# A change to a kernel

A Trainium2 kernel in Tile. Each change is traced through the code before it is run; then its result is given, and at the end why.

## The inputs

From the reference program:

~~~python
D_MODEL = 1024
BATCH = 1
SEQ = 512
DEPTH = 2
HEAD_DIM = 64
FOX_HEADS = 8
NSA_HEADS = 8
NSA_KV_HEADS = 2
NSA_GROUP = NSA_HEADS // NSA_KV_HEADS
CMP_BLOCK = 32
CMP_STRIDE = 16
CMP_HIDDEN = 4 * HEAD_DIM
SEL_BLOCK = 64
SEL_TOPK = 16
WINDOW = 512
Q_BLOCK = 128
ROPE_THETA = 500000.0
ROPE_DIM = HEAD_DIM // 4
D_FF = 4 * D_MODEL
RMS_EPS = 1e-6
FORGET_BIAS_INIT = 3.0
FORCE_SCORE = 1e6
NEG_BIG = -1e30
FOX_W = FOX_HEADS * HEAD_DIM
NSA_W = NSA_HEADS * HEAD_DIM
KV_W = NSA_KV_HEADS * HEAD_DIM
SPLITS = (FOX_W, FOX_W, FOX_W, FOX_HEADS, NSA_W, 6 * KV_W, 3 * NSA_HEADS, D_MODEL, D_MODEL)
D_IN = sum(SPLITS)
kernel_name = 'hybrid_fox_nsa_block'
_drawn_inputs = setup_inputs
def setup_inputs(seed: int = 0) -> dict:
    key = jax.random.key(seed)
    ks = jax.random.split(key, 17)
    f32 = jnp.float32
    nrm = lambda k, shape, fan_in: jax.random.normal(k, shape, f32) * fan_in ** -0.5
    return {
        'x': jax.random.normal(ks[0], (BATCH, SEQ, D_MODEL), f32),
        'norm_mix': 1.0 + 0.02 * jax.random.normal(ks[1], (DEPTH, D_MODEL), f32),
        'w_in': nrm(ks[2], (DEPTH, D_MODEL, D_IN), D_MODEL),
        'b_forget': FORGET_BIAS_INIT + 0.1 * jax.random.normal(ks[3], (DEPTH, FOX_HEADS), f32),
        'cmp_pos': 0.02 * jax.random.normal(ks[4], (DEPTH, 2, CMP_BLOCK, HEAD_DIM), f32),
        'cmp_w1': nrm(ks[5], (DEPTH, 2, CMP_BLOCK * HEAD_DIM, CMP_HIDDEN), CMP_BLOCK * HEAD_DIM),
        'cmp_b1': 0.02 * jax.random.normal(ks[6], (DEPTH, 2, CMP_HIDDEN), f32),
        'cmp_w2': nrm(ks[7], (DEPTH, 2, CMP_HIDDEN, HEAD_DIM), CMP_HIDDEN),
        'cmp_b2': 0.02 * jax.random.normal(ks[8], (DEPTH, 2, HEAD_DIM), f32),
        'w_o_fox': nrm(ks[9], (DEPTH, FOX_W, D_MODEL), FOX_W),
        'w_o_nsa': nrm(ks[10], (DEPTH, NSA_W, D_MODEL), NSA_W),
        'w_out': nrm(ks[11], (DEPTH, D_MODEL, D_MODEL), D_MODEL),
        'norm_mlp': 1.0 + 0.02 * jax.random.normal(ks[12], (DEPTH, D_MODEL), f32),
        'w_up': nrm(ks[13], (DEPTH, D_MODEL, D_FF), D_MODEL),
        'w_down': 0.5 * nrm(ks[14], (DEPTH, D_FF, D_MODEL), D_FF),
        'norm_final': 1.0 + 0.02 * jax.random.normal(ks[15], (D_MODEL,), f32),
    }
def setup_inputs(seed=0):
    import zlib
    import numpy as np
    out = dict(_drawn_inputs(seed))
    spreads = {}
    factors = {'norm_mix': 6.233,
     'b_forget': 3.511,
     'cmp_pos': 8.0,
     'cmp_b1': 8.0,
     'cmp_b2': 7.141,
     'norm_mlp': 3.565,
     'norm_final': 2.855}
    for name, (base, spread) in spreads.items():
        noise = np.random.default_rng([zlib.crc32(name.encode()), seed]).standard_normal(out[name].shape)
        drawn = base * np.exp(spread * noise) if base else spread * noise
        out[name] = __import__('jax').numpy.asarray(drawn.astype(out[name].dtype))
    for name, factor in factors.items():
        out[name] = (out[name] * factor).astype(out[name].dtype)
    return out
~~~

## The kernel

This version passes the check below. Parts that the changes do not touch are left out, as marked.

~~~python
from collections import deque
from contextlib import ExitStack
import numpy as np
import concourse.bacc as bacc
import concourse.bass as bass
import concourse.tile as tile
from concourse import mybir
from concourse.bass_utils import run_bass_kernel_spmd
F32 = mybir.dt.float32
F32R = mybir.dt.float32r
AF = mybir.ActivationFunctionType
OP = mybir.AluOpType
# ... lines 13 to 15 left out
T = 512
KT = D // 128
NB = T // 128
# ... lines 19 to 66 left out
def layout(a):
    d = {}
    d["xT"] = np.ascontiguousarray(a["x"].reshape(T, D).T.reshape(KT, 128, T))
    wb, wva, wg2, wo, wout, wup, wdn, wds, w1, small = ([] for _ in range(10))
# ... lines 71 to 111 left out
        small.append(np.concatenate([s[n] for n in COLS], axis=1))
# ... lines 113 to 121 left out
    cq, sq = rope_tables(np.arange(T))
    d["rope"] = np.ascontiguousarray(np.stack([cq, sq], axis=1))
    return d
def run(*gens):
    for g in gens:
        for _ in g:
            pass
class Body:
# ... lines 130 to 133 left out
        self.sb = P("sb", 1)
        self.ps = P("ps", 2, space=bass.MemoryType.PSUM)
        self.dp = P("dp", 1, space=bass.MemoryType.DRAM)
    BUFS = dict(raw=2, wh=2, wl=2, uh=8, ul=8, oh=8, ol=8, va=4, kd=2, q2=3, vn=1, e=2, t2=12, tmp=3,
                hl=1, r=1, crs=2, sx=3, small=1, cc=1, s4=6, big=1, kcz=1, g4=2)
    def t(self, tag, shape, dt=F32, name=None):
        return self.sb.tile(shape, dt, name=name or tag, tag=tag, bufs=self.BUFS[tag])
    def p(self, tag):
        return self.ps.tile([128, 512], F32, name="ps_" + tag, tag=tag, bufs=2)
# ... lines 143 to 149 left out
    def convert(self):
        nc = self.nc
        if not self.loaded:
            self.fetch()
        if not self.loaded:
            return
        raw, src, n = self.loaded.popleft()
        if self.spots:
            h, lo = self.spots.popleft()
        else:
            h = self.t("wh", [128, 1024], F32R)
            lo = self.t("wl", [128, 1024], F32R)
        nc.scalar.copy(h[:, :n], raw[:, :n])
        nc.vector.tensor_tensor(lo[:, :n], raw[:, :n], h[:, :n].bitcast(F32), op=OP.subtract)
        self.split.append((h, lo, src, n))
        self.fetch()
    def weights(self, src, n=1024):
        if not self.split:
            self.convert()
        h, lo, s, m = self.split.popleft()
# ... lines 170 to 174 left out
    spots = ()
    raws = deque()
    def gemm(self, ps, w, k0, xs, ks=8, start=True, stop=True):
        h, lo = w
# ... lines 179 to 190 left out
    def block(self, src, xs, done, tag="mm"):
        w = self.weights(src)
        ps = self.p(tag)
        yield from self.gemm(ps, w, 0, xs)
        done(ps)
    def make_u(self, x, g, k):
        nc = self.nc
        h = self.t("uh", [128, T], F32R)
        lo = self.t("ul", [128, T], F32R)
        nc.scalar.activation(h, x, AF.Copy, scale=g[:, k:k + 1])
        nc.vector.scalar_tensor_tensor(lo, x, g[:, k:k + 1], h.bitcast(F32), op0=OP.mult, op1=OP.subtract)
        return h, lo
    def sumsq(self, x, acc, last=False):
        nc = self.nc
        n = x.shape[-1]
        s = self.t("tmp", [128, T], name="sq")[:, :n]
        nc.scalar.activation(s, x, AF.Square)
        if not acc:
            self.sums = 0
            return [s]
        if last == "apart":
            return acc + [s]
        self.sums += 1
        if self.sums == 6:
            self.table(AF.Sqrt, s)
        o = acc[0]
        nc.vector.tensor_tensor(o, o, s, op=OP.add)
        return [o]
    def table(self, f, after):
        self.nc.scalar.activation(self.t("s4", [128, 1], name="warm"), after[:, :1], f)
    def rstd(self, acc, tags=("O", "O"), wait=iter(()), exp=True, copy=True):
        nc = self.nc
        n = acc[0].shape[-1] // 128
        ps = self.p(tags[0])
# ... lines 225 to 238 left out
        for _ in range(2):
            next(wait, None)
        ps = self.p(tags[1])[:, :128 * n]
# ... lines 242 to 246 left out
        R = self.t("r", [128, T], name="R")[:, :128 * n]
        nc.scalar.copy(R, ps)
        return R, rc
    def token_proj(self, srcs, n, banks, u):
        mm = self.nc.tensor.matmul
        for c in range(4):
            first = len(srcs[c]) == 2
            parts = []
            for j in range(2):
                if len(u) <= 2 * c + j:
                    self.first_u(u, 2 * c + j)
                if first:
                    h, lo = self.weights(srcs[c][j], n)
                    parts.append((h[:, :n], lo[:, :n]))
            if not first:
                h, lo = self.weights(srcs[c][0], 2 * n)
# ... lines 263 to 265 left out
            for j in range(2):
                uh, ul = u[2 * c + j]
                h, lo = parts[j]
                first, last = c == 0 and j == 0, c == 3 and j == 1
# ... lines 270 to 290 left out
    def hilo(self, x, scale):
        nc = self.nc
        hl = self.t("hl", [128, 2, T], F32R)
# ... lines 294 to 296 left out
    def k_pair(self, x, fox=None):
        hl = self.hilo(x, 1.0)
        kd = self.t("kd", [128, 2, 2, T], F32R)
        for e in range(2):
            for f in range(2):
                self.nc.sync.dma_start(kd[f * 64:(f + 1) * 64, e].bitcast(F32),
                                         hl[e * 64:(e + 1) * 64].bitcast(F32))
            if fox is not None:
# ... lines 305 to 307 left out
    def q_pair(self, x, fox=False):
        hl = self.hilo(x, 0.125)
        q2 = self.t("q2", [128, 2, T], F32R)
        for e in range(2):
            for f in range(2):
                self.nc.sync.dma_start(q2[f * 64:(f + 1) * 64, e].bitcast(F32),
                                         hl[e * 64:(e + 1) * 64, f].bitcast(F32))
# ... lines 315 to 317 left out
        for e in range(2):
# ... lines 319 to 321 left out
            self.nc.sync.dma_start(t[:64].bitcast(F32), hl[e * 64:(e + 1) * 64, 0].bitcast(F32))
            qx.append(t)
        return q2, qx
    def scores(self, u):
# ... lines 326 to 330 left out
        for i in range(NB):
            n = 128 * (i + 1)
            w = max(n, 256)
            ps = self.p("S")
# ... lines 335 to 341 left out
            nc.vector.tensor_tensor_reduce(e, ps[:, :n], self.mask[:, T - n:], -1.0, BIG, OP.add, OP.min, mx)
            nc.scalar.activation(e, e, AF.Exp, bias=mx, scale=-1.0, accum_out=sm[:, i:i + 1])
# ... lines 344 to 349 left out
        for i in range(NB):
            e = u["E"][i]
            if "gate" in u:
                nc.vector.tensor_scalar(e, e, r[:, i:i + 1], None, op0=OP.mult)
            else:
                nc.scalar.activation(e, e, AF.Copy, scale=r[:, i:i + 1])
    def transposes(self, u):
# ... lines 357 to 359 left out
        for g in range(3):
            ps = self.p("PT")
            if g < 2:
                todo = [(i, g) for i in range(g, NB)]
            else:
                todo = [(3, 3), (2, 2), (3, 2)]
            for j, (i, b) in enumerate(todo):
                nc.tensor.transpose(ps[:, j * 128:(j + 1) * 128], E[i][:, b * 128:(b + 1) * 128], self.ident)
            n = 128 * len(todo)
            h = self.t("t2", [128, T], F32R, name="pth")
            lo = self.t("t2", [128, T], F32R, name="ptl")
            nc.scalar.copy(h[:, :n], ps[:, :n])
            nc.vector.tensor_sub(lo[:, :n], ps[:, :n], h[:, :n].bitcast(F32))
            u["pt"].append((h, lo))
            yield
    def values(self, u):
        nc = self.nc
        if u.get("first", True):
            u["O"][0] = self.p("O")
        O = u["O"][0]
        first = u.get("first", True)
        pt = u["pt"]
        last = u.get("last", True)
        todo = [(0, 0, 0, 512), (1, 1, 0, 384), (2, 2, 128, 256), (3, 2, 0, 128)]
        for b, g, o, n in todo:
            v = u["v"](b)
            for f in range(2):
                nc.tensor.matmul(O[:, T - n:], v, pt[g][f][:, o:o + n],
                                 start=first and b == 0 and f == 0, stop=last and b == 3 and f == 1)
            yield
        if "after" in u:
            u["after"]()
    def out_half(self, O, o, e):
        nc = self.nc
        t = self.t("tmp", [128, T])
        s, f = slice(64 * e, 64 * e + 64), slice(64 * (1 - e), 64 * (1 - e) + 64)
        nc.scalar.copy(t[s], O[f])
        nc.vector.tensor_add(o[s], O[s], t[s])
    def out_pair(self, o):
        nc = self.nc
        h = self.t("oh", [128, T], F32R)
        lo = self.t("ol", [128, T], F32R)
        nc.scalar.copy(h, o)
        nc.vector.tensor_sub(lo, o, h.bitcast(F32))
        return h, lo
    def attend(self, units, fill, rate):
        n = len(units)
        owed = 0.0
        for t in range(n + 2):
            gens = []
            if t < n:
                while not units[t]["ready"]():
                    next(fill)
# ... lines 413 to 415 left out
            if t >= 2:
                gens.append(self.values(units[t - 2]))
            while gens:
                for g in list(gens):
                    try:
                        next(g)
                    except StopIteration:
                        gens.remove(g)
                owed += rate
                while owed >= 1.0:
                    owed -= 1.0
                    next(fill, None)
        run(fill)
    def compress(self, kc, vc, small, l):
        nc, a = self.nc, self.a
        A = []
        for x, pos in ((kc, "pos_k"), (vc, "pos_v")):
            t = [self.t("t2", [128, 8, 2, 32], name="ca") for _ in range(2)]
            v = x.rearrange("p (n j r) -> p r j n", j=8, r=2)
            for half in range(2):
                nc.vector.memset(t[half][:, :, 1, 31], 0.0)
                o = OFF[pos] + 8 * half
                nc.vector.tensor_copy(t[half][:, :, 0, 31], small[:, o:o + 8])
                for h in range(2):
                    for r in range(2):
                        copy = nc.scalar.copy if half else nc.vector.tensor_copy
                        copy(t[half][r * 64:(r + 1) * 64, :, h, :31], v[h * 64:(h + 1) * 64, r, :, half:half + 31])
                yield
            A.append(t)
        hp = self.p("O")
        loaded = deque()
# ... lines 447 to 453 left out
        for c in range(0, 8, 2):
# ... lines 455 to 458 left out
            w = [loaded.popleft() for _ in range(4)]
            for j in (3, 2, 1, 0):
                jj = 2 * c + j
                for i in (1, 0):
                    nc.tensor.matmul(hp[64 * i:64 * i + 64, :256], A[i][jj // 8][:, jj % 8],
# ... lines 464 to 468 left out
        nc.scalar.copy(h, hp[:, :256])
        pt = self.p("S")
# ... lines 471 to 479 left out
        nc.vector.tensor_scalar(x3, x3, 0.044715, 1.0, op0=OP.mult, op1=OP.add)
        nc.vector.tensor_mul(x3, x3, g)
        nc.scalar.activation(x3, x3, AF.Tanh, scale=float(np.sqrt(2.0 / np.pi)))
        G = self.t("tmp", [128, 4, 64], name="G")
        nc.vector.scalar_tensor_tensor(G, x3, 1.0, g, op0=OP.add, op1=OP.mult)
# ... lines 485 to 491 left out
        ps = self.p("S")
# ... lines 493 to 501 left out
        nc.scalar.activation(k, ps[:, :64], AF.Identity, bias=small[:, OFF["b2k"]:OFF["b2k"] + 1], scale=0.5)
# ... lines 503 to 508 left out
        nc.scalar.copy(self.kcz[:, :, 0, 96:128], k2)
# ... lines 510 to 512 left out
        for hk in range(2):
            nc.vector.scalar_tensor_tensor(v[:, hk], pv[:, hk * 64:hk * 64 + 64], 0.5, b2v, op0=OP.mult, op1=OP.add)
        for k in range(4):
            s = slice(32 * k, 32 * k + 32)
            z = self.vz[s, :, k % 2]
            nc.scalar.copy(z[:, :, :64], v[s])
            nc.vector.tensor_sub(z[:, :, 64:], v[s], z[:, :, :64].bitcast(F32))
    def cmp_probs(self, hk, q2):
        nc = self.nc
        sc = self.p("S")
# ... lines 523 to 528 left out
        nc.scalar.copy(s, sc)
        pt = self.p("PT")
        for b in range(NB):
            sl = slice(b * 128, (b + 1) * 128)
# ... lines 533 to 546 left out
        nc.vector.tensor_reduce(z, x3, AX.X, OP.add)
# ... lines 548 to 553 left out
        pt = self.p("PT")
        for b in range(NB):
            sl = slice(b * 128, (b + 1) * 128)
            nc.tensor.transpose(pt[:, sl], x[:, sl], self.ident)
        self.pc[hk] = []
        for f in range(2):
            c = self.t("t2", [128, T], F32R, name="cp")
            s, o = (slice(64 * e, 64 * e + 64) for e in (f, 1 - f))
            nc.scalar.copy(c[s], pt[s])
# ... lines 563 to 581 left out
    def forget(self, z):
        nc = self.nc
        f = [self.t("s32", [128, 32], name="f") for _ in range(5)]
        e, s, s2, p, m = f
        nc.vector.scalar_tensor_tensor(e, z, -1.0, z, op0=OP.mult, op1=OP.min)
        nc.scalar.activation(e, e, AF.Exp)
        nc.vector.tensor_scalar(s, e, 2.0, None, op0=OP.add)
# ... lines 589 to 591 left out
        nc.vector.tensor_scalar(p, s2, 1.0 / 15, None, op0=OP.mult)
        for c in (13, 11, 9, 7, 5, 3):
            nc.vector.scalar_tensor_tensor(p, p, 1.0 / c, s2, op0=OP.add, op1=OP.mult)
        nc.vector.scalar_tensor_tensor(p, p, 1.0, s, op0=OP.add, op1=OP.mult)
        nc.vector.tensor_scalar(m, z, 0.0, None, op0=OP.min)
        nc.vector.scalar_tensor_tensor(p, p, 2.0, m, op0=OP.mult, op1=OP.subtract)
        ps = self.p("S")
        for b in range(NB):
            lg = p[:, b * 8:(b + 1) * 8]
            s = slice(b * 128, (b + 1) * 128)
# ... lines 602 to 604 left out
        nc.scalar.copy(self.CC[0:8], ps[:8])
        nc.vector.tensor_sub(self.CC[32:40], ps[:8], self.CC[0:8].bitcast(F32))
    BUFS.update(th=1, s32=5, gates=1, z=1)
    def bank(self):
        return self.p(self.turn_tag())
    def turn_tag(self):
        self.turn += 1
        return ("mm", "S", "PT", "O")[self.turn % 4]
    turn = -1
    def order(self, l):
# ... lines 615 to 617 left out
        for c in range(4):
            s = a["wva"][l, c]
# ... lines 620 to 632 left out
                yield wb[14 + m // 2], 1024
        yield from ((wb[24 + m], 1024) for m in range(8))
        yield from ((wo[1][m], 1024) for m in range(4))
        yield from ((flat(a["wout"][l, m]), 1024) for m in range(8))
        yield from ((flat(a["wup"][l, j]), 1024) for j in range(self.PLAIN))
        yield from ((flat(a["wdn"][l, m]), 1024) for m in range(8))
        yield None
        if l + 1 < L:
            yield from ((a["wdt"][m], 1024, "e") for m in range(2))
        else:
            yield from ((flat(a["wde"][m]), 1024, *(("e",) if m < 2 else ())) for m in range(8))
# ... lines 644 to 656 stand in the diff
        run(g)
        small = self.small
        g2 = [self.p(t) for t in ("mm", "mm", "O", "O")]
        g = self.token_proj([[a["wg2"][l, c].rearrange("p j m -> p (j m)")] for c in range(4)], 288, g2, u)
        VF = []
        for b in range(NB):
            v = self.t("va", [128, 8, 128], F32R, name="vf")
            pv = va[b].rearrange("p (h d) -> p h d", h=8)
            nc.scalar.activation(v[:, :, :64], pv, AF.Copy, scale=rc[:, b:b + 1])
            nc.vector.scalar_tensor_tensor(v[:, :, 64:], pv, rc[:, b:b + 1], v[:, :, :64].bitcast(F32),
                                           op0=OP.mult, op1=OP.subtract)
            VF.append(v)
        run(g)
# ... lines 670 to 673 left out
        nc.vector.tensor_scalar(rch, rc, 0.5, None, op0=OP.mult)
        for b in range(NB):
            pv = g2[b][:, :256].rearrange("p (h d) -> p h d", h=4)
            r = rc[:, b:b + 1]
            nc.vector.scalar_tensor_tensor(z[:, b], g2[b][:, 256:264], r, small[:, OFF["bf"]:OFF["bf"] + 8],
                                           op0=OP.mult, op1=OP.add)
            nc.scalar.activation(th[:, b], g2[b][:, 264:288], AF.Tanh, scale=rch[:, b:b + 1])
            nc.scalar.activation(VN[:, b, :, :64], pv, AF.Copy, scale=r)
            nc.vector.scalar_tensor_tensor(VN[:, b, :, 64:], pv, r, VN[:, b, :, :64].bitcast(F32),
                                           op0=OP.mult, op1=OP.subtract)
        self.gates = gt = self.t("gates", [128, NB, 3, 8])
        nc.vector.tensor_scalar(gt, th.rearrange("p b (h c) -> p b c h", c=3), 0.5, 0.5, op0=OP.mult, op1=OP.add)
        for b in range(NB):
            nc.vector.tensor_scalar(gt[:, b, 0], gt[:, b, 0], self.const("rowv")[:, b:b + 1], None, op0=OP.mult)
        self.CRS = self.t("crs", [128, 2, T])
        nc.sync.dma_start(self.CRS, a["rope"])
        for i in range(2):
            nc.vector.tensor_tensor(self.CRS[:, i], self.CRS[:, i], R, op=OP.mult)
        self.forget(z.rearrange("p b h -> p (b h)"))
        st = {}
        def proj(i, key, fn, tag="mm"):
            def done(ps):
                st[key] = fn(ps)
            return self.block(wb[i], u, done, tag)
        def fox_unit(h):
            p, e = divmod(h, 2)
            un = dict(q=lambda: st["qa", p][0][:, e], qx=lambda: st["qa", p][1][e], k=lambda: st["ka", p][:, e], O=[None],
                      ready=lambda: ("qa", p) in st and ("ka", p) in st,
                      v=lambda b: VF[b][:, h])
            def after():
                if e == 0:
                    st["oa", p] = self.t("tmp2", [128, T], name="o")
                self.out_half(un["O"][0], st["oa", p], e)
                if e == 1:
                    st["oa", p] = self.out_pair(st["oa", p])
            un["after"] = after
# ... lines 710 to 715 left out
        def cmp_gen(hk):
            yield from self.cmp_probs(hk, [st.get(("qb", p)) for p in range(4)])
        def fill1():
# ... lines 719 to 722 left out
            rest = chain(fox_proj(2), fox_proj(3), proj(10, "ks", lambda ps: self.k_pair(self.roped(ps))),
                         qproj(0), qproj(1))
            yield from alternate(c, rest)
            yield from proj(11, "kw", lambda ps: self.k_pair(self.roped(ps)))
        self.pc = {}
        run(fox_proj(0, ("PT", "PT")))
        self.attend([fox_unit(h) for h in range(8)], fill1(), self.FOX_FILL)
        MA = [self.t("va", [128, 2, T], name="ma") for _ in range(4)]
        ya = [st["oa", p] for p in range(4)]
        def nsa_units(h):
# ... lines 733 to 735 left out
            def after():
                nc.tensor.matmul(O[0], self.vz[:, hk, r % 2], self.pc[hk][r // 2], start=False, stop=True)
                if e == 0:
                    st["ob", p] = self.t("tmp2", [128, T], name="o")
                self.out_half(O[0], st["ob", p], e)
                if e == 1:
                    st["ob", p] = self.out_pair(st["ob", p])
            q = lambda: st["qb", p][:, e]
            ready = lambda: ("qb", p) in st and "ks" in st
            a_ = dict(ready=ready, q=q, k=lambda: st["ks"][:, hk], O=O, v=lambda b: VN[:, b, hk], last=False,
                      gate=lambda: gt[:, :, 1, h])
            b_ = dict(ready=lambda: hk in self.pc and "kw" in st, q=q, k=lambda: st["kw"][:, hk], O=O, v=lambda b: VN[:, b, 2 + hk], first=False, last=False,
                      gate=lambda: gt[:, :, 2, h], after=after)
            return [a_, b_]
        def half(kind, m, w):
            xs = ya if kind == 0 else yb
            ps = self.p("mm")
            yield from self.gemm(ps, w, 4 * (m % 2), xs, ks=4)
            st["y"] = ps
        def gate_tanh(ps, tag="tmp"):
            s = self.t(tag, [128, T], name="gate")
            nc.vector.tensor_mul(s, ps, R)
            nc.scalar.activation(s, s, AF.Tanh, scale=0.5)
            return s
        def gated(m0):
# ... lines 761 to 763 left out
            for m in (m0, m0 + 1):
                yield from half(0, m, w)
                nc.vector.scalar_tensor_tensor(MA[m // 2][:, m % 2], st["ga", m], 1.0, st["y"],
                                               op0=OP.add, op1=OP.mult)
# ... lines 768 to 783 left out
        def mix():
            y = MA[len(mixed) // 2][:, len(mixed) % 2]
            h = self.t("oh", [128, T], F32R)
            lo = self.t("ol", [128, T], F32R)
            nc.scalar.activation(h, y, AF.Copy, scale=0.5)
            nc.vector.scalar_tensor_tensor(lo, y, 0.5, h.bitcast(F32), op0=OP.mult, op1=OP.subtract)
            mixed.append((h, lo))
        for m in range(8):
            if m % 2 == 0:
                w = self.weights(a["wo"][l, 1, m // 2].rearrange("p i c -> p (i c)"))
            run(half(1, m, w))
            t, y = st["gb", m], MA[m // 2][:, m % 2]
            nc.vector.scalar_tensor_tensor(t, t, 1.0, st["y"], op0=OP.add, op1=OP.mult)
# ... lines 797 to 801 left out
        x = [self.t("t2", [128, T], name="x") for _ in range(KT)]
        for k in range(KT):
            nc.scalar.dma_start(x[k], self.x_src[k])
        acc = []
        gm = self.gain[:, 16 * l + 8:16 * l + 16]
        u = []
        for m in range(8):
            ps = self.bank()
            w = self.weights(a["wout"][l, m].rearrange("p k c -> p (k c)"))
            run(self.gemm(ps, w, 0, mixed))
            nc.vector.tensor_add(x[m], x[m], ps)
            u.append(self.make_u(x[m], gm, m))
            acc = self.sumsq(x[m], acc, m == 7)
        return self.mlp(l, x, u, acc, gm)
    PLAIN = 8
    def mlp(self, l, x, u, acc, gm):
        nc, a = self.nc, self.a
        S = Pairs(self, l, x, gm)
        c4 = lambda: self.t("crs", [128, 2, T], name="c")
# ... lines 821 to 833 stand in the diff
        def act(ps, half):
            c = half[0][:, half[1]]
# ... lines 836 to 842 stand in the diff
            ps = self.bank()
            w = self.weights(a["wup"][l, j].rearrange("p k c -> p (k c)"))
            run(self.gemm(ps, w, 0, u))
            if j % 2 == 0:
                c = c4()
            pend.append((ps, (c, j % 2)))
            if j == 0:
                continue
            if R is None:
                R, _ = self.rstd(acc, (self.turn_tag(), self.turn_tag()))
                prep = S.prepare(R)
            for p in pend:
                act(*p)
            pend = []
            next(prep, None)
            next(prep, None)
        def downs():
            for m in range(8):
                ps = self.bank()
                w = self.weights(a["wdn"][l, m].rearrange("p k c -> p (k c)"))
# ... lines 863 to 868 stand in the diff
            chunks.append(S.chunk(3, 3))
        conv = S.convert(0)
        for i in range(40):
            next(D)
            if i % 5 in (0, 4):
                for _ in range(4):
                    next(prep, None)
            if i == 32:
                S.load(1)
            if i % 5 == 2 and i > 10:
                next(conv, None)
                if i > 20:
# ... lines 881 to 921 stand in the diff
                if m % 4 == 0:
# ... lines 923 to 937 stand in the diff
        n = T // 2
        spots = []
        for _ in range(2):
            t = self.t("kd", [128, 2, 1024], F32R, name="wkd")
            spots.append((t[:, 0], t[:, 1]))
        for tag in ("va", "va", "q2"):
            spots.append(tuple(self.t(tag, [128, 1024], F32R, name="w" + tag) for _ in range(2)))
        t = self.t("vn", [128, 2, 1024], F32R, name="wvn")
        spots.append((t[:, 0], t[:, 1]))
        spots = deque(spots)
        self.spots = spots
        ws = []
        xs = [[(h[:, s], lo[:, s]) for h, lo in acts] for s in (slice(0, n), slice(n, T))]
        def weigh():
            ws.append(self.weights(wdn[len(ws)].rearrange("p k c -> p (k c)")))
        def products(f, m):
            if f == 0 and m:
                weigh()
            ps = self.bank()[:, :n]
            if f == 0 and m == 0:
                weigh()
                yield from self.gemm(ps, ws[0], 0, xs[f][:7], ks=7, stop=False)
                p1 = self.bank()[:, :n]
                weigh()
                yield from self.gemm(p1, ws[1], 0, xs[f][:7], ks=7, stop=False)
                yield from self.gemm(ps, ws[0], 7, xs[f][7:], ks=1, start=False)
                add(f, 0, ps)
                yield from self.gemm(p1, ws[1], 7, xs[f][7:], ks=1, start=False)
                add(f, 1, p1)
            else:
                yield from self.gemm(ps, ws[m], 0, xs[f])
                add(f, m, ps)
        def add(f, m, ps):
            xm = x[m][:, f * n:(f + 1) * n]
            nc.vector.tensor_add(xm, xm, ps)
            acc[f] = self.sumsq(xm, acc[f], m == 7 and ("sum", "apart")[f])
            nc.scalar.activation(xm, xm, AF.Copy, scale=self.gain[:, 32 + m:33 + m])
        def out(f, wait):
            R, _ = self.rstd(acc[f], (self.turn_tag(), self.turn_tag()), wait=wait, exp=False, copy=f == 0)
            for k, w in ((0, 1), (1, 1), (2, 2), (4, 2), (6, 2)):
                y = self.t("t2", [128, 2, n], name="y")[:, :w]
                for j in range(w):
                    eng = nc.gpsimd if f == 0 and k + j in (0, 3, 5, 7) else nc.vector
                    eng.tensor_tensor(y[:, j], x[k + j][:, f * n:(f + 1) * n], R, op=OP.mult)
                nc.sync.dma_start(a["yT"][f, :, k:k + w], y)
        acc = [[], []]
        run(chain(*[products(0, m) for m in (0, 2, 3, 4, 5, 6, 7)]))
        rest = chain(*[products(1, m) for m in range(8)])
        for _ in range(6):
            next(rest)
        out(0, rest)
        run(rest)
# ... lines 990 to 998 left out
    def first_u(self, u, k):
# ... lines 1000 to 1002 left out
        self.acc = self.sumsq(x, self.acc, k == KT - 1)
    def go(self):
# ... lines 1005 to 1011 left out
        ps = self.p("PT")
        for _ in range(self.WARM):
# ... lines 1014 to 1016 left out
        self.xs = [self.dp.tile([128, T], F32, name=f"xs{k}") for k in range(KT)]
        self.x_src = [a["xT"][k] for k in range(KT)]
        self.acc, u = [], []
        self.plan = deque(x for l in range(L) for x in self.order(l))
        self.loaded, self.split = deque(), deque()
        self.raws = deque(("e", "e"))
        for l in range(L):
            u = self.layer(l, u)
            self.x_src = self.xs
class Pairs:
    def __init__(self, body, l, x, gm):
        self.b, self.nc, self.l, self.x, self.gm = body, body.nc, l, x, gm
# ... lines 1029 to 1035 stand in the diff
        up(4)
        for c, gs in ((0, (5, 6, 7, 8)), (1, (9, 10, 11, 12))):
            for g in gs:
                up(g)
            for i in range(4):
                self.src.append((wds[c, 2 * i + 1], wds[c, 2 * i], 4))
        for g in (13, 14, 15):
            up(g)
        if l + 1 < L:
            for i in range(4):
                self.src.append((body.a["wd3"][2 * i + 1], body.a["wd3"][2 * i], 3))
    def prepare(self, R):
        b, nc = self.b, self.nc
        t12h, t12l = (b.t("kd", [128, 2, 4, 256], F32R, name="t12") for _ in range(2))
        t34h = b.t("vn", [128, 2, 4, 256], F32R, name="t34")
        one = lambda tag: b.t(tag, [128, 4, 256], F32R, name="b_" + tag)
        t3l, t4l, h11, l11 = (one("va") for _ in range(4))
        h21, l21, h22 = (one("q2") for _ in range(3))
        l22 = one("hl")
        xs = [(h11, l11), (t12h[:, 0], t12l[:, 0]), (t12h[:, 1], t12l[:, 1]), (t34h[:, 1], t4l),
              (t34h[:, 0], t3l), (h21, l21), (h22, l22)]
        self.xs = [[(h[:, p], lo[:, p]) for p in range(4)] for h, lo in xs]
        V = nc.vector
        for p in range(4):
            q = []
            for i in (p, p + 4):
                t = b.t("t2", [128, T], name="bs")
                V.scalar_tensor_tensor(t, self.x[i], self.gm[:, i:i + 1], R, op0=OP.mult, op1=OP.mult)
                q.append(t)
                yield
            (b11, b12), (b21, b22) = ((t[:, :256], t[:, 256:]) for t in q)
            t12, t34 = (b.t("t2", [128, 2, 256], name="ts") for _ in range(2))
            V.tensor_tensor(t12[:, 0], b12, b11, op=OP.subtract)
            V.tensor_tensor(t12[:, 1], b22, t12[:, 0], op=OP.subtract)
            yield
            V.tensor_tensor(t34[:, 0], b12, b22, op=OP.subtract)
            V.tensor_tensor(t34[:, 1], b21, t12[:, 1], op=OP.subtract)
            yield
            A = nc.scalar
            A.copy(t12h[:, :, p], t12)
            A.copy(t34h[:, :, p], t34)
            A.copy(h11[:, p], b11)
            A.copy(h21[:, p], b21)
            A.activation(h22[:, p], b22, AF.Copy, scale=-1.0)
            f = lambda ap: ap.bitcast(F32)
            V.tensor_tensor(t12l[:, :, p], t12, f(t12h[:, :, p]), op=OP.subtract)
            yield
            V.tensor_tensor(t3l[:, p], t34[:, 0], f(t34h[:, 0, p]), op=OP.subtract)
            V.tensor_tensor(t4l[:, p], t34[:, 1], f(t34h[:, 1, p]), op=OP.subtract)
            yield
            V.tensor_tensor(l11[:, p], b11, f(h11[:, p]), op=OP.subtract)
            V.tensor_tensor(l21[:, p], b21, f(h21[:, p]), op=OP.subtract)
            yield
            V.scalar_tensor_tensor(l22[:, p], b22, -1.0, f(h22[:, p]), op0=OP.mult, op1=OP.subtract)
            yield
    def pin(self, first):
        b, last = self.b, {}
        for i in self.nc.cur_bb.bb.instructions[first:]:
            if i.engine in last:
                b.tc.add_manual_dep(i, last[i.engine].name, mybir.DependencyInfo(
                    mybir.DependencyClass.NoSync, mybir.DependencyReason.DATA), reason="order")
            last[i.engine] = i
    def chunk(self, c, n):
        return [[None] * n for _ in range(7)]
    def combos(self, c, xs, p):
        b, nc = self.b, self.nc
        V, A = nc.vector, nc.scalar
        f = lambda ap: ap.bitcast(F32)
        pair = lambda tag, dt=F32R: b.t(tag, [128, 2, 256], dt, name="k_" + tag)
        t13, t24 = (pair("tmp", F32) for _ in range(2))
        b11, b12, b21, b22 = (c[:, i, s] for i in range(2) for s in (slice(0, 256), slice(256, T)))
        q = b.t(("wh", "wl")[p % 2], [128, 4, 256], F32R, name="k_q")
        z = pair("t2")
        h13, h24 = pair("oh"), pair("oh")
        l13, l24 = pair("ol"), pair("ol")
        for i, hl in enumerate(((q[:, 0], q[:, 2]), (h13[:, 0], l13[:, 0]), (h24[:, 0], l24[:, 0]),
                                (h24[:, 1], l24[:, 1]), (h13[:, 1], l13[:, 1]), (q[:, 1], q[:, 3]),
# ... lines 1113 to 1140 stand in the diff
            *rows, p = self.src[k]
            self.raw[k] = []
            for r in rows:
                t = b.t(("e", "raw")[k % 2], [128, 1024], name="raw")[:, :256 * p]
                self.nc.sync.dma_start(t, r)
                self.raw[k].append(t)
    def blocks(self, k):
        r1, r2 = self.raw[k]
        n = 128 * self.src[k][2]
        return r1[:, :n], r1[:, n:], r2[:, :n], r2[:, n:]
    def sum(self, k, i):
        if k < len(self.src):
            a11, _, a21, a22 = self.blocks(k)
            s = self.sums.setdefault(k, {})
            o = s[i] = self.b.t("sx", [128, 512])[:, :128 * self.src[k][2]]
            x, y = (a21, a22) if i == 1 else (s[1], a11)
            self.nc.vector.tensor_tensor(o, x, y, op=OP.add)
    def source(self, k, i):
        a11, a12, _, a22 = self.blocks(k)
        s = self.sums.get(k, {})
        return (a11, s.get(1), s.get(2), a22, a11, a12, s.get(2))[i]
    def cast(self, k, i):
        ops = self.ops.setdefault(k, {})
        if k < len(self.src) and i not in ops:
            b = self.b
            n = 128 * self.src[k][2]
            h = b.t("uh", [128, 512], F32R, name="sh")[:, :n]
            lo = b.t("ul", [128, 512], F32R, name="sl")[:, :n]
            b.nc.scalar.copy(h, self.source(k, i))
            ops[i] = (h, lo)
    def rest(self, k, i):
        if k < len(self.src) and (k, i) not in self.rested:
            self.rested.add((k, i))
            nc = self.nc
# ... lines 1175 to 1187 stand in the diff
        for i in (0, 1, 2, 5, 4, 3, 6):
# ... lines 1189 to 1194 stand in the diff
        n = len(xs[i])
        def mm(w, x, **kw):
            self.nc.tensor.matmul(ps, w, x, skip_group_check=True, **kw)
        for p in range(n):
            c = slice(p * 128, (p + 1) * 128)
            xh, xl = xs[i][p]
# ... lines 1201 to 1297 stand in the diff
def beside(a, b):
    for _ in b:
        next(a, None)
        yield
    yield from a
def alternate(a, b):
    live = [a, b]
    while live:
        for g in list(live):
            try:
                next(g)
            except StopIteration:
# ... lines 1310 to 1326 left out
~~~

## The check

Each version is built for the chip and then run in the instruction-level simulator with its race detector on. The run must end, and the outputs must be finite and agree with the reference within bounds. A version can fail by a data race, a semaphore race, a deadlock, NaN or inf, wrong values, a read of memory that it has not written, or a refusal by the build. The simulator fills memory that was never written with NaN and refuses most reads of bytes that still belong to an earlier tile. Tile gives a tile its slot at its first write; tiles of one tag take their slots in the order in which the code first writes them, while other ready work may be reordered; a deadlock over slots is found when the kernel is built. The race detector takes semaphore waits and drains, with what follows from them, as order. Queue order serves between TensorE's matmuls and transposes, except in the row-tile case below; on another engine it does not order a compute instruction's write after an earlier compute instruction's read, whatever the distance. It also counts as data races, when nothing orders them, two engines on one PSUM bank and 32-partition quadrant, reads included; two matmuls from different row tiles of one tiling mode into one bank and quadrant; and two Pool instructions in which different Q7 cores both read or both write the same 16 partitions, the cores being counted from each operand's start partition. A wait on an engine's compute instruction covers its earlier compute instructions. Most reads of SBUF or PSUM bytes last written under another tensor's name are refused, padding included.

## Change 1, to the kernel above

~~~diff
--- before.py
+++ after.py
@@ -644,13 +644,15 @@
     def layer(self, l, u):
         nc, a = self.nc, self.a
         wb = a["wb"][l].rearrange("m p k c -> m p (k c)")
-        va = [self.p(t) for t in ("S", "S", "PT", "PT")]
+        va = [self.p(t) for t in ("PT", "S", "PT", "S")]
         src = [[a["wva"][l, c].rearrange("p j m -> p (j m)")] for c in range(4)]
         if l == 0:
             src[0] = [a["wva"][l, 0][:, j] for j in range(2)]
         g = self.token_proj(src, 512, va, u)
-        for _ in range(6 if l else 8):
+        for i in range(6 if l else 8):
             next(g)
+            if l and i == 2:
+                self.acc = self.late()
         self.R, self.rc = R, rc = self.rstd(self.acc, ("O", "O"), wait=g)
         if l:
             self.pinned()
@@ -821,13 +823,9 @@
         def plain(c, out):
             hl = [(self.t("oh", [128, T], F32R), self.t("ol", [128, T], F32R)) for _ in range(2)]
             out += hl
-            for _ in range(4):
-                yield
-            for i in range(2):
-                h, lo = hl[i]
-                nc.scalar.copy(h, c[:, i])
-                yield
-                nc.vector.tensor_tensor(lo, c[:, i], h.bitcast(F32), op=OP.subtract)
+            cast = lambda i: nc.scalar.copy(hl[i][0], c[:, i])
+            rest = lambda i: nc.vector.tensor_tensor(hl[i][1], c[:, i], hl[i][0].bitcast(F32), op=OP.subtract)
+            return dict(hq=lambda: cast(0), h13=lambda: cast(1), ql=lambda: rest(0), l13=lambda: rest(1))
         R = None
         pend = []
         acts = []
@@ -836,7 +834,8 @@
             nc.vector.scalar_tensor_tensor(c, ps, 0.0, R, op0=OP.max, op1=OP.mult)
             nc.scalar.activation(c, c, AF.Square)
             if half[1]:
-                run(plain(half[0], acts))
+                for f in plain(half[0], acts).values():
+                    f()
         halves = []
         S.load(0)
         for j in range(self.PLAIN):
@@ -863,6 +862,9 @@
                 yield from self.gemm(ps, w, 0, acts)
                 nc.vector.tensor_add(x[m], x[m], ps)
                 yield
+        def soon():
+            self.spots = deque([[self.t("va", [128, 1024], F32R, name="wva") for _ in range(2)]])
+            self.convert()
         D = downs()
         chunks = [S.chunk(c, 4) for c in (1, 2)]
         if l + 1 < L:
@@ -881,41 +883,33 @@
                     next(conv, None)
         run(prep)
         run(conv)
-        todo = S.todo
-        up = lambda g: S.up(g, c4)
         last = []
         mark = len(nc.cur_bb.bb.instructions)
-        c = up(4)
-        todo.append(S.combos(c, chunks[0], 0))
-        for p, g in enumerate((5, 6, 7)):
-            c = up(g)
-            todo.append(S.combos(c, chunks[0], p + 1))
-        c = up(8)
+        def up(job, *args):
+            c = S.up(c4)
+            S.jobs[S.done - 1] = job(c, *args)
+        for p in range(4):
+            up(S.combos, chunks[0], p)
+        up(S.combos, chunks[1], 0)
         S.down(chunks[0])
-        todo.append(S.combos(c, chunks[1], 0))
-        for p, g in enumerate((9, 10, 11)):
-            c = up(g)
-            todo.append(S.combos(c, chunks[1], p + 1))
-        c = up(12)
-        S.down(chunks[1])
+        for p in range(1, 4):
+            up(S.combos, chunks[1], p)
         if l + 1 < L:
-            todo.append(S.combos(c, chunks[2], 0))
-            for p, g in enumerate((13, 14)):
-                c = up(g)
-                todo.append(S.combos(c, chunks[2], p + 1))
-            c = up(15)
-            todo.append(plain(c, last))
-            S.down(chunks[2])
+            up(S.combos, chunks[2], 0)
+            S.down(chunks[1])
+            for p in (1, 2):
+                up(S.combos, chunks[2], p)
+            up(plain, last)
+            S.down(chunks[2], ({}, dict(h13=soon), dict(h13=soon)))
         else:
-            todo.append(plain(c, last))
-            for g in (13, 14, 15):
-                c = up(g)
-                todo.append(plain(c, last))
+            up(plain, last)
+            S.down(chunks[1])
+            for _ in range(3):
+                up(plain, last)
         S.flush()
         self.pinned = lambda: S.pin(mark)
         u_next = []
         if l + 1 < L:
-            acc = []
             self.load_small(l + 1)
             for m in range(8):
                 ps = self.bank()
@@ -923,15 +917,18 @@
                     w = self.weights(a["wdt"][m // 4])
                 run(self.gemm(ps, w, 2 * (m % 4), last, ks=2))
                 nc.vector.tensor_add(x[m], x[m], ps)
-                nc.scalar.dma_start(self.xs[m], x[m])
                 for k in range(max(m - 1, 0), m) if m < 7 else (6, 7):
                     u_next.append(self.make_u(x[k], self.gain[:, 16 * l + 16:16 * l + 24], k))
-            for m in range(8):
-                acc = self.sumsq(x[m], acc, m == 7)
+            def late():
+                acc = []
+                for m in range(8):
+                    acc = self.sumsq(x[m], acc, m == 7)
+                    nc.sync.dma_start(self.xs[m], x[m])
+                return acc
+            self.late = late
         else:
             self.pinned()
             self.last(x, last, a["wde"])
-        self.acc = acc
         return u_next
     def last(self, x, acts, wdn):
         nc, a = self.nc, self.a
@@ -1029,7 +1026,7 @@
         self.raw, self.ops, self.src = {}, {}, []
         self.done = 0
         self.sums, self.rested = {}, set()
-        self.todo = deque()
+        self.jobs = {}
         wup, wds = body.a["wup"][l], body.a["wds"][l]
         flat = lambda m: wup[m].rearrange("p k c -> p (k c)")
         up = lambda g: self.src.append((flat(2 * g + 1), flat(2 * g), 4))
@@ -1113,28 +1110,30 @@
                                 (z[:, 0], z[:, 1]))):
             xs[i][p] = hl
         sub = lambda o, x, y: V.tensor_tensor(o, x, y, op=OP.subtract)
-        yield
-        sub(t13[:, 0], b12, b11)
-        sub(t13[:, 1], b12, b22)
-        yield
-        sub(t24[:, 0], b22, t13[:, 0])
-        sub(t24[:, 1], b21, t24[:, 0])
-        yield
-        yield
-        A.copy(q[:, :2], c[:, :, :256])
-        A.copy(h13, t13)
-        sub(q[:, 2:], c[:, :, :256], f(q[:, :2]))
-        yield
-        A.copy(h24, t24)
-        sub(l13, t13, f(h13))
-        sub(l24, t24, f(h24))
-        yield
-        A.activation(z[:, 0], b22, AF.Copy, scale=-1.0)
-        V.scalar_tensor_tensor(z[:, 1], b22, -1.0, f(z[:, 0]), op0=OP.mult, op1=OP.subtract)
+        def t13_():
+            sub(t13[:, 0], b12, b11)
+            sub(t13[:, 1], b12, b22)
+        def t24_():
+            sub(t24[:, 0], b22, t13[:, 0])
+            sub(t24[:, 1], b21, t24[:, 0])
+        return dict(t13=t13_, t24=t24_,
+                    hq=lambda: A.copy(q[:, :2], c[:, :, :256]),
+                    h13=lambda: A.copy(h13, t13), h24=lambda: A.copy(h24, t24),
+                    hz=lambda: A.activation(z[:, 0], b22, AF.Copy, scale=-1.0),
+                    ql=lambda: sub(q[:, 2:], c[:, :, :256], f(q[:, :2])),
+                    l13=lambda: sub(l13, t13, f(h13)), l24=lambda: sub(l24, t24, f(h24)),
+                    lz=lambda: V.scalar_tensor_tensor(z[:, 1], b22, -1.0, f(z[:, 0]), op0=OP.mult, op1=OP.subtract))
+    JOB = ("t13", "t24", "hq", "h13", "ql", "hz", "h24", "l13", "l24", "lz")
+    def side(self, k, name):
+        job = self.jobs.get(k, {}).pop(name, None)
+        if job:
+            job()
     def flush(self):
-        self.close()
-        while self.todo:
-            run(self.todo.popleft())
+        for name in ("relu21", "relu11", "relu2", "sq", "o3"):
+            self.after(name)
+        for k in sorted(self.jobs):
+            for name in self.JOB:
+                self.side(k, name)
     def load(self, k):
         if k < len(self.src):
             b = self.b
@@ -1175,13 +1174,16 @@
             h, lo = self.ops[k][i]
             src = self.source(k, i)
             nc.vector.tensor_tensor(lo, src, h.bitcast(F32), op=OP.subtract)
+    def add(self, k, i):
+        if k < len(self.src):
+            nc = self.nc
             a11, a12, a21, _ = self.blocks(k)
             if i == 0 and self.src[k][2] < 4:
                 nc.vector.tensor_tensor(a11, a11, a21, op=OP.add)
             elif i == 0:
                 nc.gpsimd.dma_start(a11, a21, accum_op=OP.add)
-            elif i == 2:
-                nc.gpsimd.dma_start(src, a12, accum_op=OP.add)
+            else:
+                nc.gpsimd.dma_start(self.sums[k][2], a12, accum_op=OP.add)
     def convert(self, k):
         self.sum(k, 1)
         self.sum(k, 2)
@@ -1189,6 +1191,8 @@
             self.cast(k, i)
             yield
             self.rest(k, i)
+            if i in (0, 2):
+                self.add(k, i)
             yield
     def product(self, ps, k, i, xs, new):
         h, lo = self.ops[k][i]
@@ -1201,97 +1205,106 @@
             mm(h[:, c], xh, start=new and p == 0, stop=False)
             mm(h[:, c], xl, start=False, stop=False)
             mm(lo[:, c], xh, start=False, stop=p == n - 1)
-    def unit(self, xs, out):
+    def after(self, name):
+        f = self.post.pop(name, None)
+        if f:
+            f()
+    def unit(self, xs, steps):
         b, nc = self.b, self.nc
         A = nc.scalar
         k = self.done
         self.done += 1
         n = k + 1
-        cast, rest = self.cast, self.rest
+        cast, rest, after = self.cast, self.rest, self.after
         bank = lambda: b.bank()[:, :256]
+        prev = lambda name: self.side(k - 1, name)
         def product(ps, i, new=False):
             self.product(ps, k, i, xs, new)
-        def side():
-            if self.todo and next(self.todo[0], StopIteration) is StopIteration:
-                self.todo.popleft()
         yz = b.t("tmp2", [128, 2, 256], name="yz")
         y, z = yz[:, 0], yz[:, 1]
-        a, q, d = bank(), bank(), bank()
+        a, q, d, r = bank(), bank(), bank(), bank()
+        now, post = steps(a, q, d, r, y, z)
         product(a, 0, True)
+        self.side(k - 2, "l24")
+        cast(k, 4)
+        self.sum(n, 1)
+        after("relu21")
+        cast(n, 0)
+        rest(k, 4)
+        after("relu11")
+        product(d, 1, True)
         A.activation(q, a, AF.Copy, scale=-1.0)
-        cast(n, 0)
-        self.close()
         rest(k, 3)
         self.load(k + 2)
         if k == len(self.src) - 2:
             b.plan.popleft()
             b.fetch()
-        self.sum(n, 1)
+        after("relu2")
+        rest(n, 0)
+        cast(k, 6)
+        product(q, 2)
         self.sum(n, 2)
-        side()
-        product(d, 1, True)
+        self.add(n, 0)
+        after("sq")
+        rest(k, 6)
         cast(n, 1)
-        rest(n, 0)
-        side()
-        product(q, 2)
+        product(a, 5)
+        prev("t13")
         A.activation(y, q, AF.Copy, scale=-1.0)
-        cast(k, 6)
         cast(n, 2)
+        prev("t24")
+        prev("hq")
+        self.side(k - 2, "lz")
+        product(q, 4)
+        now("o0")
+        rest(n, 2)
+        self.add(n, 2)
+        A.copy(z, d)
+        prev("h13")
+        prev("ql")
+        prev("hz")
+        product(d, 6)
+        prev("h24")
         rest(n, 1)
-        side()
-        product(a, 5)
-        A.copy(z, d)
+        A.copy(r, q)
+        prev("l13")
         cast(n, 5)
-        rest(k, 6)
-        rest(n, 2)
-        side()
-        product(q, 4)
-        r = bank()
-        A.copy(r, q)
+        cast(n, 3)
+        product(r, 3)
+        now("out2")
+        now("out1")
+        after("o3")
         rest(n, 5)
-        side()
-        out(0, a)
-        product(d, 6)
-        out(1, q, z)
-        cast(n, 4)
-        side()
-        product(r, 3)
-        out(2, d, y)
-        rest(n, 4)
-        cast(n, 3)
-        side()
-        self.left = lambda: out(3, r)
-    def close(self):
-        self.left()
-        self.left = lambda: None
-    def left(self):
-        pass
-    def up(self, g, c4):
+        self.post = post
+    post, jobs = {}, None
+    def up(self, c4):
         V, A = self.nc.vector, self.nc.scalar
         c = c4()
-        def out(i, ps, s=None):
-            if i == 0:
-                A.activation(c[:, 1, :256], ps, AF.Relu)
-            elif i == 1:
-                V.tensor_tensor(c[:, 0, 256:], s, ps, op=OP.add)
-            elif i == 2:
-                V.tensor_tensor(c[:, 1, 256:], s, ps, op=OP.subtract)
-            else:
-                A.activation(c[:, 0, :256], ps, AF.Relu)
-                A.activation(c[:, :, 256:], c[:, :, 256:], AF.Relu)
-                A.activation(c, c, AF.Square)
-        self.unit(self.xs, out)
+        def steps(a, q, d, r, y, z):
+            fs = dict(out2=lambda: V.tensor_tensor(c[:, 1, 256:], y, d, op=OP.subtract),
+                      out1=lambda: V.tensor_tensor(c[:, 0, 256:], z, q, op=OP.add))
+            post = dict(relu21=lambda: A.activation(c[:, 0, :256], r, AF.Relu),
+                        relu11=lambda: A.activation(c[:, 1, :256], a, AF.Relu),
+                        relu2=lambda: A.activation(c[:, :, 256:], c[:, :, 256:], AF.Relu),
+                        sq=lambda: A.activation(c, c, AF.Square))
+            return (lambda name: fs.get(name, int)()), post
+        self.unit(self.xs, steps)
         return c
-    def down(self, xs):
+    def down(self, xs, jobs=()):
         V = self.nc.vector
+        def add(x, ps, op=OP.add):
+            V.tensor_tensor(x, x, ps, op=op)
         for m in range(4):
             x2, x1 = self.x[2 * m], self.x[2 * m + 1]
-            def out(i, ps, s=None, x1=x1, x2=x2):
-                xa = (x1[:, :256], x2[:, 256:], x1[:, 256:], x2[:, :256])[i]
-                if s is not None:
-                    V.tensor_tensor(xa, xa, s, op=OP.add)
-                V.tensor_tensor(xa, xa, ps, op=OP.subtract if i == 2 else OP.add)
-            self.unit(xs, out)
+            def steps(a, q, d, r, y, z, x1=x1, x2=x2):
+                l, h = slice(0, 256), slice(256, T)
+                fs = dict(o0=lambda: add(x1[:, l], a),
+                          out2=lambda: (add(x1[:, h], y), add(x1[:, h], d, OP.subtract)),
+                          out1=lambda: (add(x2[:, h], z), add(x2[:, h], q)))
+                return (lambda name: fs.get(name, int)()), dict(o3=lambda: add(x2[:, l], r))
+            self.unit(xs, steps)
+            if m < len(jobs):
+                self.jobs[self.done - 1] = jobs[m]
 def chain(*gens):
     for g in gens:
         yield from g
~~~

### Trace

1. The diff, in order.
 - `layer`: `va` tags become PT, S, PT, S; the `next(g)` loop calls `self.late()` at `i == 2` when `l` is nonzero.
 - `plain` returns a dict of four lambdas over two `oh` and two `ol` tiles; `act` calls all four at once.
 - `soon` takes two `va` tiles as a spot and calls `convert`.
 - The unit schedule: `todo` generators become `S.jobs`, keyed by unit number; each chunk's last `up` now registers its job before `S.down`.
 - `late` holds the square sums and the stores to `self.xs`, now on `nc.sync`.
 - `combos` returns closures; `side` and `flush` run them.
 - The DMA accumulate moves from `rest` to `add`.
 - `unit` is reordered; `r` is taken with `a, q, d`; `post` carries the late steps.
 - `up` and `down` express their outputs as `steps`.

2. `va` tags. Two PT and two S tiles are still taken, two slots each. Only which token block sits in which bank changes, and `va[b]` follows the list. Closed.

3. `late`. Are the x tiles alive at its call in layer 1? The closure holds layer 0's `x`, and its reads precede any layer 1 `t2` tile in the printed code. `u` already has 8 entries, so `first_u` is not called. The stores to `self.xs` come before the loads `nc.scalar.dma_start(x[k], self.x_src[k])`; both go through a Tile tile, so the dependency is tracked. `self.acc` is set before `rstd(self.acc, ...)`. Closed.

4. Products in `unit`. Order: 0, 1, 2, 5, 4, 6, 3. `q` is seeded from `-a` before product 5 touches `a`; `y` copies `-q` before product 4; `z` copies `d` before product 6; `r` copies `q` after product 4. `out2` is `y - d`, `out1` is `z + q`. These are the old values. `relu11` reads `a` one unit later; unit k+1 uses the other slot of the tag, and unit k+2's first write of that bank comes after the read. Closed.

5. `add`. Does the accumulate destroy an operand too early? `add(n, 0)` follows `cast(n, 0)`, `rest(n, 0)` and `sum(n, 2)`; `cast(n, 4)`, which wants a11 + a21, runs one unit later. `add(n, 2)` follows `rest(n, 2)` and precedes `cast(k, 6)` of the next unit. In order.

6. `uh` slots, 8 of them, seven casts per unit: 4k, 0n, 6k, 1n, 2n, 5n, 3n. For each cast a product has released the tile of eight casts before: for 6k that of 0k (product done at the top of the unit), for 1n 6 of k-1, for 2n 1k, for 5n 2k, for 3n 5k. Each product is earlier in the code. For `ul` the first writes go 4k, 3k, 0n, 6k, 2n, 1n, 5n; the tiles of eight first writes before 1n and 5n are 2k and 1k, both consumed. `sx` with 3 slots: `sum(n, 1)` takes s2 of k-1, last read by `rest(k-1, 6)`. Closed.

7. Job timing. `up` runs the unit and then does `S.jobs[S.done - 1] = job(c, *args)`. Unit 0 gets chunk 0 p=0, units 1 to 3 get p=1 to 3, and unit 4 gets `S.combos, chunks[1], 0`. Only then comes `S.down(chunks[0])`, units 5 to 8. In unit 5, `prev` is `self.side(4, name)`, so chunk 1's p=0 casts are issued inside the first down unit. The job of unit 3 has `l24` and `lz` in unit 5 through `side(k - 2, ...)`, ahead of products 2 and 6. Values are in order; the slots need a count.

8. Slots for chunk 0. Each `combos` call takes two `oh`, two `ol`, one `q` from `("wh", "wl")[p % 2]`, and one `t2` for `z`. Four calls: 8 `oh`, 8 `ol`, 2 `wh`, 2 `wl`, 4 `t2`. The printed limits are `wh=2, wl=2`, `oh=8, ol=8`, `t2=12`, with 8 `t2` held by x. Every one is full once unit 4 has run its jobs. These operands are `chunks[0]`, read by all four downs: unit 8 still reads `q` in products 0 and 5, `h13` in 1 and 4, `h24` in 2 and 3, `z` in 6.

9. Does unit 5 ask for a further slot? `prev("hq")` runs `A.copy(q[:, :2], c[:, :, :256])`, the first write of a third `wh` tile. It can get its slot only after the p=0 tile's last reader, product 5 of unit 8. `prev("h13")` likewise asks for a ninth `oh`, and `prev("hz")` for a thirteenth `t2`. In the old code `S.down(chunks[0])` stood before `todo.append(S.combos(c, chunks[1], 0))`, so those writes came after unit 8 had been issued.

10. Could the scheduler set the copy aside and run the downs first? Without further edges it could, since no product of units 5 to 8 reads chunk 1. But `self.pinned = lambda: S.pin(mark)` with `mark` taken before the first unit, and `pin` adds for each instruction from there an edge to the previous one of its engine, `tc.add_manual_dep(i, last[i.engine].name, ...)`. It is called in layer 1 through `if l:` / `self.pinned()`, and covers these units. So on ScalarE everything after the `hq` copy follows it.

11. The cycle in unit 5. After `prev("hq")` on ScalarE comes `A.copy(z, d)`. `product(d, 6)` accumulates onto `d` and must wait for that read; `product(r, 3)` needs the later `A.copy(r, q)`. TensorE is pinned too, so units 6 to 8 come after these products. The `hq` copy waits for product 5 of unit 8, which waits for product 6 of unit 5, which waits for `A.copy(z, d)`, which waits for the `hq` copy. It closes, with no dependence on timing.

12. Other places of the same shape. `up(S.combos, chunks[2], 0)` precedes `S.down(chunks[1])`, and in the last layer `up(plain, last)` precedes it: plain's two `oh` tiles come on top of chunk 1's 8. By contrast, before `S.down(chunks[2])` there are three combos with 6 `oh` tiles and one plain with 2, exactly 8, which fits.

13. `soon` runs in units 22 and 23 of layer 0. `b.plan.popleft()` and `fetch` in unit 22 precede its first call. The fetch takes `e` slots after `rest(k, 3)`, when the raws of unit 22 have had their last read. The body of `fetch` is left out; nothing printed points to a fault there.

14. Weighing. Data flow, PSUM seeding, `uh`, `ul` and `sx` hold. The slot demand in unit 5 exceeds `wh`, `oh` and `t2` while the pinned ScalarE order forbids running past it, so the build should find that cycle in layer 0's first down, before any simulation. The forecast is a deadlock over slots.

Verdict before the run: it deadlocks (chance of passing: 5 in 100).

### Result

The version deadlocked.

~~~text
DeadlockException: Deadlock detected!
Tile raw_6002 (needed by I-6003, InstDMACopy from kernel.py::1144) is waiting for a slot of tag 'e' of pool 'sb' (bufs=2); all of that tag's slots are held by raw_5695, raw_5697.
Tile k_q_5803 (needed by I-5901, InstTensorCopy from kernel.py::1120) is waiting for a slot of tag 'wh' of pool 'sb' (bufs=2); all of that tag's slots are held by k_q_5173, k_q_5487.
If the tiles on a line above must be live at the same time, raise bufs= for their tag or give some of them another tag.
  line 1336, in kernel: nc = build(arrays)
  line 1331, in build: with tile.TileContext(nc) as tc, ExitStack() as ctx:
~~~

## Trying a fix

Steps 7 to 11 hold: I-5901 at line 1120 is unit 5's `hq` copy, `k_q_5803` is the third `wh` tile, and k_q_5173 and k_q_5487 are chunk 0's. The `e` line follows from it. Registration must follow `S.down`, also at step 12's places.

~~~diff
--- before.py
+++ after.py
@@ -886,16 +886,16 @@
         last = []
         mark = len(nc.cur_bb.bb.instructions)
-        def up(job, *args):
+        def up(job, *args, first=None):
             c = S.up(c4)
+            if first is not None:
+                S.down(first)
             S.jobs[S.done - 1] = job(c, *args)
         for p in range(4):
             up(S.combos, chunks[0], p)
-        up(S.combos, chunks[1], 0)
-        S.down(chunks[0])
+        up(S.combos, chunks[1], 0, first=chunks[0])
         for p in range(1, 4):
             up(S.combos, chunks[1], p)
         if l + 1 < L:
-            up(S.combos, chunks[2], 0)
-            S.down(chunks[1])
+            up(S.combos, chunks[2], 0, first=chunks[1])
             for p in (1, 2):
                 up(S.combos, chunks[2], p)
@@ -903,6 +903,5 @@
             S.down(chunks[2], ({}, dict(h13=soon), dict(h13=soon)))
         else:
-            up(plain, last)
-            S.down(chunks[1])
+            up(plain, last, first=chunks[1])
             for _ in range(3):
                 up(plain, last)
~~~

The jobs of units 4 and 12 now get keys 8 and 16, so their first writes follow the last reads of the previous chunk. The held `c` is last read in unit 10 or 18, before `out2` writes the next tile in its `crs` slot. Chunk 2 and plain still need exactly 8 `oh`. The main risk is a second fault that the deadlock hid, in `late` or in `soon` with the left-out `fetch`. A pass is more likely than not. Chance of passing: 76 in 100.

The patched version passed the check.

The pass confirms that keys 8 and 16 open the cycle; `soon` and `late` build and run with it. On a chip it was not run. "Registration must follow `S.down`" is too strong: storing the job under key 8 beforehand would serve too. Not each held `c` is read until "unit 10 or 18": layer 1's plain reads it last in unit 17. The patch cures the fault, giving up the overlap of these jobs with the first down unit.

## Why change 1 failed

Tile gives a tile its slot at its first write, and with all slots of the tag held that write waits for a release. A pinned engine order then turns a wait for a later reader into a cycle where that reader needs work pinned behind the write. Before the change, `S.down(chunks[0])` stood before `todo.append(S.combos(c, chunks[1], 0))`, so the first writes came after the readers in every queue, and the same pins did no harm.

On a chip. The build stops while the instructions are being ordered, so no program exists and nothing reaches a chip.

The trace in hindsight. The forecast before the first run was right, and steps 8 to 11 decided it. The message confirms `wh`; the wait on `e` was not foreseen and is likely secondary. Step 8 is false in one count: "Every one is full once unit 4 has run its jobs". By then `ol` has 7 of its 8 first writes, as `l24` of p = 3 is written in unit 5 by `self.side(k - 2, "l24")`. Step 12 named the same shape before `S.down(chunks[1])` in both branches, and the patched version moves both. Step 13 left `fetch` open because its body is left out; the patched version keeps that part and passes.

To carry over. When a job that first writes new tiles is moved ahead of readers of the old tiles of its tags, count the slots at its first write and check whether a pinned engine order keeps those readers behind it.
